# A change to a kernel

A Trainium2 kernel in raw Bass. Each change is traced through the code before it is run; then its result is given, and at the end why.

## The inputs

From the reference program:

~~~python
D_MODEL = 2048
BATCH = 1
SEQ = 256
DEPTH = 1
HEAD_DIM = 128
NSA_HEADS = 8
NSA_KV_HEADS = 2
NSA_GROUP = NSA_HEADS // NSA_KV_HEADS
CMP_BLOCK = 32
CMP_STRIDE = 16
SEL_BLOCK = 64
N_SEL = 16
WINDOW = 512
SEL_QUERY_BLOCK = 64
FORCE_BONUS = 1e4
DSA_HEADS = 8
KV_LATENT = 256
IDX_HEADS = 4
IDX_DIM = 64
DSA_TOPK_MAX = 256
QUERY_BLOCK = 128
GMLP_GROUPS = 8
GMLP_GROUP_DIM = 128
GMLP_WIDTH = GMLP_GROUPS * GMLP_GROUP_DIM
GMLP_CHUNK = 128
N_BRANCHES = 3
BRANCH_WIDTH = D_MODEL // 2
KV_COLS = NSA_KV_HEADS * HEAD_DIM
IN_SPLITS = (NSA_HEADS * HEAD_DIM,
             KV_COLS, KV_COLS,
             KV_COLS, KV_COLS,
             KV_COLS, KV_COLS,
             NSA_HEADS * 3,
             DSA_HEADS * HEAD_DIM,
             KV_LATENT,
             IDX_HEADS * IDX_DIM,
             IDX_DIM,
             IDX_HEADS,
             2 * GMLP_WIDTH,
             N_BRANCHES * D_MODEL)
IN_COLS = sum(IN_SPLITS)
N_GROUPS = 4
EXPERTS_PER_GROUP = 4
~~~

The reference program's inputs, by name, type and shape:

~~~text
x: float32 [1, 256, 2048]
w_in: float32 [1, 2048, 12380]
cmp_w1: float32 [1, 2, 4096, 128]
cmp_w2: float32 [1, 2, 128, 128]
cmp_pe: float32 [1, 2, 32, 128]
w_uk: float32 [1, 8, 256, 128]
w_uv: float32 [1, 8, 256, 128]
kv_norm_g: float32 [1, 256]
gmlp_ln_g: float32 [1, 1024]
gmlp_ln_b: float32 [1, 1024]
gmlp_w_s: float32 [1, 8, 128, 128]
gmlp_b_s: float32 [1, 8, 128]
w_branch: float32 [1, 3, 1024, 2048]
w_out: float32 [1, 2048, 2048]
ln1_g: float32 [1, 2048]
ln1_b: float32 [1, 2048]
router_group_w: float32 [1, 2048, 4]
router_group_b: float32 [1, 4]
router_expert_w: float32 [1, 2048, 16]
router_expert_b: float32 [1, 16]
expert_w_gate: float32 [1, 16, 2048, 512]
expert_w_up: float32 [1, 16, 2048, 512]
expert_w_down: float32 [1, 16, 512, 2048]
ln2_g: float32 [1, 2048]
ln2_b: float32 [1, 2048]
~~~

## The kernel

This version passes the check below. Parts that the changes do not touch are left out, as marked.

~~~python
from contextlib import ExitStack, contextmanager
import numpy as np
import concourse.bass as bass
from concourse import mybir
F32, F32R, I32 = mybir.dt.float32, mybir.dt.float32r, mybir.dt.int32
ALU, ACT, AX = mybir.AluOpType, mybir.ActivationFunctionType, mybir.AxisListType
P = 128
D = 2048
S = 256
T = S // P
KT = D // P
HEADS, KV, HD = 8, 2, 128
GROUP = HEADS // KV
# ... lines 14 to 24 left out
SLOTS = 64
# ... lines 26 to 36 left out
C_QB, C_CKV, C_QI, C_KI, C_UV, C_GM = 2584, 3608, 3864, 4120, 4188, 6236
# ... lines 38 to 42 left out
UNIT = 2048
RAW, SPLIT = 6, 2
QUADS = KT // 4
class Chain:
    def __init__(self, eng, sem):
        self.eng, self.sem, self.n, self.off = eng, sem, 0, 0
    def link(self, ins):
        self.n += 1
        ins.then_inc(self.sem, 1)
        self.eng.wait_ge(self.sem, self.off + self.n)
# ... lines 53 to 61 left out
def build(nc, A, out):
    offset = [1152]
    made = {}
    def at(name, off, shape, dt=F32):
        return nc.alloc_sbuf_tensor_at(name, shape, dt, offset=off)
    def sb(name, shape, dt=F32):
        size = -(-int(np.prod(shape[1:])) * 4 // 32) * 32
        off = offset[0]
        offset[0] += size
        assert offset[0] <= 229344, (name, offset[0])
        made[name] = off
        return at(name, off, shape, dt)
    with ExitStack() as ctx:
        def sem(name):
            return ctx.enter_context(nc.semaphore(name))
        w_in = A["w_in"][0]
        units = []
        def chunk_units(c0):
            for q in range(QUADS):
                src = w_in[q * 512:(q + 1) * 512, c0:c0 + 512].rearrange("(k p) n -> p k n", p=P)
# ... lines 82 to 92 left out
        w1u = len(units)
        for j in range(2):
            for q in range(2):
                src = A["cmp_w1"][0, j, q * 2048:(q + 1) * 2048, :].rearrange("(l p) m -> p l m", p=P)
                units.append((src, 16, P))
# ... lines 98 to 105 left out
        chunk("u1", C_UV + 512)
        U0 = len(units)
        NCH = len(chunks)
# ... lines 109 to 114 stand in the diff
        raw = sb("raw", [P, RAW, UNIT])
        whi = sb("whi", [P, SPLIT, UNIT], F32R)
        wlo = sb("wlo", [P, SPLIT, UNIT], F32R)
        xhi = sb("xhi", [P, KT, S], F32R)
        xlo = sb("xlo", [P, KT, S], F32R)
# ... lines 120 to 127 stand in the diff
        ident = sb("ident", [P, P])
        dist = sb("dist", [P, 3 * P])
        ddsa = sb("ddsa", [P, 3 * P])
        distc = sb("distc", [P, T, NC + 1])
        slopes = sb("slopes", [P, HEADS])
        rowok = sb("rowok", [P, 1])
        gall = sb("gall", [P, GROUP, 12])
        sm = sb("sm", [P, T, NSM])
        qst = sb("qst", [P, 2, S])
        sP = sb("sP", [P, 4, 3 * P])
        sC = sb("sC", [P, 2, T, CG])
        pT = sb("pT", [P, 4, 512])
        khT = sb("khT", [P, 2, S])
        vh = sb("vh", [P, 2, T, HD])
        wuk = sb("wuk", [P, 2, 2, HD])
        wuv = sb("wuv", [P, 2, 2, HD])
        sig = sb("sig", [P, T, 512])
# ... lines 145 to 215 left out
        before, ones = carve(1, "before", [P, P]), carve(1, "ones", [P, P])
# ... lines 217 to 228 left out
        gb, gbT = at("gb", made["cT"], [2 * QUADS, 512]), carve(1, "gbT", [P, 2 * KT])
        wrg, wre = at("wrg", made["ddsa"], [P, KT, NG]), at("wre", made["dist"], [P, KT, NE])
        nmr = carve(1, "nmr", [P, T])
        wc = carve(1, "wc", [P, 2])
        assert small[1] <= made["pT"] + 8192
        main = [ctx.enter_context(nc.psum_tensor(f"main{j}", [P, 2, 512], F32)) for j in range(2)]
        att = ctx.enter_context(nc.psum_tensor("att", [P, 4, 512], F32))
        def sems(names):
# ... lines 237 to 243 stand in the diff
        x_ps, x_hi, x_lo, consts, part_hi, part_lo = sems("x_ps x_hi x_lo consts part_hi part_lo")
        part_in = [sem(f"part_in{k}") for k in range(4)]
        gn_in, pe_in, pe_ps, pe_out, w2_in, kvg_in, late_in = sems("gn_in pe_in pe_ps pe_out w2_in kvg_in late_in")
# ... lines 247 to 251 left out
        q_st, s_ps, s_max, s_exp, s_scaled = sems("q_st s_ps s_max s_exp s_scaled")
        p_ps, p_out, o_ps, o_hi, att_free = sems("p_ps p_out o_ps o_hi att_free")
        uk_in = [sem(f"uk_in{j}") for j in range(4)]
# ... lines 255 to 263 left out
        mlanded = [sem(f"mlanded{j}") if shared[j] is None else landed[shared[j]] for j in range(NP)]
# ... lines 265 to 299 left out
        def first_units(sp, some):
            for r in some:
                if r < 4:
                    sp.wait_ge(unit_used, U1)
                elif r < 6:
                    sp.wait_ge(m_ps, 8)
                elif r < 6 + RAW:
                    sp.wait_ge(lo_done, U1 + 11 + r - 6)
                else:
                    sp.wait_ge(unit_used, U1 + 4 * QUADS - (1 if r < 8 + RAW else 0))
# ... lines 310 to 331 left out
        def moe_pe(pe, residual_T, route):
# ... lines 333 to 360 left out
            pe.matmul(main[1][:, 1, 0:T * NE], ones[:], flat, start=True, stop=True).then_inc(r_ps, 1)
# ... lines 362 to 369 left out
            def scatter(c, before):
                pe.wait_ge(y_lo, before * 4 + c + 1)
                for t in range(T):
# ... lines 373 to 377 left out
                    pe.matmul(main[1][:, n % 2, :], rows, ylo[:, c % 2, :], start=False, stop=True).then_inc(sc_ps, 1)
            def last_scatter(c, m):
                pe.wait_ge(y_out, 1 + c)
                for n in range(T * c, T * c + T):
                    t, cols = blocks[n]
# ... lines 383 to 386 left out
            def step(m, turns=None):
                fixed = m if turns is None else None
                def unit(r):
                    j, value = landed_value(r, fixed, turns)
                    return mraw[j], mlanded[j], value
                def gate_up(q):
                    pe.wait_ge(xg_out, 1 + q + m * 4)
                    for w in range(2):
                        for a in range(2):
                            _, landed_, value = unit(4 * q + 2 * w + a)
                            pe.wait_ge(landed_, value)
                        for kk in range(4):
                            k = 4 * q + kk
                            for a in range(2):
                                src = unit(4 * q + 2 * w + a)[0]
                                half = slice(a * SLOTS, (a + 1) * SLOTS)
# ... lines 403 to 438 left out
                if turns is not None and turns[0] == "last":
                    pe.wait_ge(ht_out, 2 + m * 2)
                    for c in range(4):
                        for a in range(2):
                            _, landed_, value = unit(4 * QUADS + 2 * c + a)
                            pe.wait_ge(landed_, value)
                        for f in range(DE // P):
                            for a in range(2):
                                src = unit(4 * QUADS + 2 * c + a)[0]
                                half = slice(a * SLOTS, (a + 1) * SLOTS)
# ... lines 449 to 455 left out
                for f in range(DE // P):
                    if f % 2 == 0:
                        pe.wait_ge(ht_out, 1 + f // 2 + m * 2)
                    for a in range(2):
                        _, landed_, value = unit(4 * QUADS + 2 * f + a)
                        pe.wait_ge(landed_, value)
                    for c in range(4):
                        for a in range(2):
                            src = unit(4 * QUADS + 2 * f + a)[0]
                            half = slice(a * SLOTS, (a + 1) * SLOTS)
# ... lines 466 to 478 left out
        def act_tail(act, copy_T):
            copy_T(2)
            act.wait_ge(lt_ps, 1)
            act.activation(lgT[:], att[:, 3, 0:S], ACT.Copy).then_inc(lt_out, 1)
            act.activation(warm[:, 0:1], rowok[:], ACT.Sqrt)
            for t in range(T):
                act.wait_ge(t_ps, 4 + t)
                act.activation(xT[:, :, t * P:(t + 1) * P], att[:, t, :].rearrange("p (k s) -> p k s", s=P),
                               ACT.Copy).then_inc(t_out, 1)
# ... lines 488 to 499 left out
            def pair_step(m, final):
# ... lines 501 to 510 left out
                for j in range(2):
                    cols = slice(j * 256, (j + 1) * 256)
# ... lines 513 to 543 left out
        def dve_moe(dve, ch):
# ... lines 545 to 626 left out
            def add(m, n, t, cols):
                dve.wait_ge(sc_ps, n + 1 + m * 8)
                dve.tensor_tensor(out_acc[:, t, cols], out_acc[:, t, cols], main[1][:, n % 2, :], ALU.add).then_inc(sc_free, 1)
            def gated(m):
                dve.wait_ge(wsl_out, 1 + m)
                for j in range(2):
                    cols = slice(j * 256, (j + 1) * 256)
# ... lines 634 to 644 left out
            def final_adds(m):
# ... lines 646 to 655 left out
                dve.tensor_scalar(bag[:, :, 1], bag[:, :, 1], EPS, None, ALU.add).then_inc(l2_var, 1)
            def start_sum():
# ... lines 658 to 660 left out
                for t in range(T):
                    for q in range(QUADS):
                        cols = slice(q * 512, (q + 1) * 512)
# ... lines 664 to 688 left out
            def second(n):
                t, cols = blocks[n]
                dve.wait_ge(centred, n + 1)
                dve.scalar_tensor_tensor(out_acc[:, t, cols], out_acc[:, t, cols], rstd[:, t:t + 1], l2b[:, cols], ALU.mult,
                                         ALU.add).then_inc(out_ok, 1)
# ... lines 694 to 702 left out
        def dve_tail(dve, link, lo_at, merged):
            def residual(c):
                if c == 0:
                    dve.wait_ge(xr_in, 64)
                if c < 3:
                    dve.wait_ge(unit_used, U1 + (c + 1) * QUADS)
                cols = slice(c * 512, (c + 1) * 512)
                for t in range(T):
                    if c == 3:
                        if t == 0:
                            dve.wait_ge(rt_ok, 1)
                        else:
                            dve.wait_ge(unit_used, U1 + 4 * QUADS)
# ... lines 716 to 730 left out
            for u in range(U1 + 2, U1 + 16):
# ... lines 732 to 736 left out
                if u == U1 + 12:
                    dve.wait_ge(gw_ok, 1)
                    dve.tensor_reduce(sums[:, 0, :], wr[:, :, 0:NG + NE].rearrange("p k n -> p n k"), AX.X, ALU.add)
                    dve.tensor_reduce(sums[:, 1, :], bw[:].rearrange("p k n -> p n k"), AX.X, ALU.add).then_inc(gs_ok, 1)
# ... lines 741 to 750 left out
            dve.tensor_scalar(bag[:, :, 1], bag[:, :, 1], EPS, None, ALU.add).then_inc(l1_var, 1)
# ... lines 752 to 762 left out
        def _(sp):
            def load_x(q):
                cols = slice(q * 512, (q + 1) * 512)
                sp.dma_start(xin[:, :, cols], A["x"][0].rearrange("(t p) d -> p t d", p=P)[:, :, cols]).then_inc(x_in[q], 16)
            def load(u, slot, src, k, n, turn=None):
                if turn is None:
                    if u >= RAW:
                        sp.wait_ge(lo_done, u - RAW + 1)
                else:
                    sp.wait_ge(lo_done, turn)
                width = src.shape[-1]
                sp.dma_start(view(raw, slot, k, n)[:, :, 0:width], src).then_inc(landed[slot], 16)
            load_x(0)
            for k in range(4):
                sp.dma_start(raw[:, 0, k * 512:(k + 1) * 512], w_in[k * P:(k + 1) * P, C_CKV:C_CKV + 512]).then_inc(part_in[k], 16)
# ... lines 778 to 788 left out
            for b, n in enumerate(BR):
                with sp.Fori(0, 4) as i:
                    for j in range(UB):
                        u = U0 + b * 4 * UB + j
                        if j < QUADS:
                            src = w_in[j * 512:(j + 1) * 512, bass.ds(C_GM + n * D + i * 512, 512)]
                        else:
                            q = j - QUADS
                            col = (i + 4) % 4 * 512
                            src = A["w_branch"][0, n, q * 512:(q + 1) * 512, bass.ds(col, 512)]
# ... lines 799 to 810 left out
            for c in range(4):
                for q in range(QUADS):
                    u = U1 + c * QUADS + q
                    if u == U1 + 4:
                        sp.wait_ge(unit_used, U1 - 2)
# ... lines 816 to 819 left out
                    src = A["w_out"][0, q * 512:(q + 1) * 512, c * 512:(c + 1) * 512]
                    load(u, u % RAW, src.rearrange("(k p) n -> p k n", p=P), 4, 512)
            moe_loads(sp)
            for n, (t, cols) in enumerate(blocks):
                sp.wait_ge(out_ok, n + 1)
                sp.dma_start(out[0, t * P:(t + 1) * P, cols], out_acc[:, t, cols]).then_inc(out_done, 16)
            sp.wait_ge(out_done, 16 * len(blocks))
        @block.gpsimd
        def _(pool):
# ... lines 829 to 843 left out
            for h in range(HEADS):
                pool.memset(slopes[:, h:h + 1], 2.0 ** (-8.0 * (h + 1) / HEADS)).then_inc(consts, 1)
# ... lines 846 to 859 left out
            for t in range(T):
                pool.wait_ge(v_nrm, t + 1)
                ch.link(pool.tensor_tensor(vt[:, t, :], vt[:, t, :], lng[:], ALU.mult))
                pool.tensor_tensor(vt[:, t, :], vt[:, t, :], lnb[:], ALU.add).then_inc(v_ok, 1)
            pool.wait_ge(step_free, 9)
# ... lines 865 to 883 left out
        def _(pe):
# ... lines 885 to 904 left out
            def tokens(o, k, t, bh, bl, start, stop, skip=False):
                cols = slice(t * P, (t + 1) * P)
                return mm3(o, xhi[:, k, cols], xlo[:, k, cols], bh, bl, start, stop, skip)
            def features(o, k, wh, wl, start, stop, skip=False):
# ... lines 909 to 914 stand in the diff
                    pe.wait_ge(chunk_out, c - 1)
                return main[c % 2], chunks[name][1]
            def feature_chunk(name, hook=None):
                ps, u0 = start_chunk(name)
                for q in range(QUADS):
                    u = u0 + q
                    unit_ready(u)
                    wh, wl = view(whi, u % SPLIT, 4, 512), view(wlo, u % SPLIT, 4, 512)
# ... lines 923 to 928 left out
                    ins.then_inc(unit_used, 1)
                    if hook:
                        hook(u)
            def mixed_chunk(name, f0, t0, hook=None):
                ps, u0 = start_chunk(name)
# ... lines 934 to 940 stand in the diff
                    for kk in range(4):
                        k = 4 * q + kk
                        if u == 0:
                            if kk % 2 == 0:
                                pe.wait_ge(x_lo, kk // 2 + 1)
                            if kk < 3:
# ... lines 947 to 952 stand in the diff
                                     k == 0 and m == 0, k == KT - 1, True)
                        for t in range(T):
                            ins = tokens(ps[:, 1, t * 256:(t + 1) * 256], k, t, wh[:, kk, t0:t0 + 256],
# ... lines 956 to 958 left out
                    ins.then_inc(unit_used, 1)
                    if hook:
                        hook(u)
            def token_chunk(name, hook=None):
                ps, u0 = start_chunk(name)
                for q in range(QUADS):
                    u = u0 + q
                    unit_ready(u)
                    wh, wl = view(whi, u % SPLIT, 4, 512), view(wlo, u % SPLIT, 4, 512)
# ... lines 968 to 971 left out
                    ins.then_inc(unit_used, 1)
# ... lines 973 to 982 left out
            ins.then_inc(unit_used, 1)
            def index_key(u):
                if u == chunks["kcvc"][1]:
                    pe.wait_ge(pe_in, 16)
                    pe.transpose(att[:, 2, 0:2 * CMP], pein[:], ident[0:2 * CMP, 0:2 * CMP]).then_inc(pe_ps, 1)
                    pe.wait_ge(chunk_out, 2)
# ... lines 989 to 1015 left out
                    ins.then_inc(c_ps, 1)
            mixed_chunk("slc", 0, 256, latent_T)
            for j, (xh, xl) in enumerate(((xpkh, xpkl), (xpvh, xpvl))):
# ... lines 1019 to 1027 stand in the diff
                                  wl[:, l:l + LB, :].rearrange("p l m -> p (l m)"), q == 0 and l == 0,
                                  q == 1 and l == 16 - LB)
                    ins.then_inc(unit_used, 1)
            def compress2(u):
# ... lines 1032 to 1068 left out
                                            vt[:, c, g * HD:(g + 1) * HD], wsT[:, g, :], start=True, stop=True,
                                            skip_group_check=True)
                    ins.then_inc(mix_ps, 1)
            feature_chunk("qb1", spatial)
# ... lines 1073 to 1079 stand in the diff
                        if nsa:
                            c0 = q * (CW + P)
                            pe.matmul(att[:, 2 * a, c0 + CW:c0 + CW + n], rows, ksT[:, a, 0:n], start=(q == 0), stop=True,
# ... lines 1083 to 1089 left out
            def transposes(n_done, nsa):
                pe.wait_ge(s_scaled, n_done)
                for a in range(2):
                    for s_ in range(2 if nsa else 1):
                        seg = 2 * a + s_ if nsa else a
# ... lines 1095 to 1099 left out
            def values(n_done, nsa):
                pe.wait_ge(p_out, n_done)
# ... lines 1102 to 1118 left out
            def latent_kv(i, n_done):
                for a in range(2):
                    pe.wait_ge(uk_in[2 * a], 16 * n_done)
                    pe.wait_ge(uk_in[2 * a + 1], 16 * n_done)
# ... lines 1123 to 1132 left out
            def merged(c):
                pe.wait_ge(step_free, 10 + c)
                for j in (2 * c, 2 * c + 1):
                    if j >= 4:
                        pe.wait_ge(m_lo, j - 3)
                    for kk in range(2):
                        for t in range(T):
                            k = 2 * j + kk
                            ins = pe.transpose(att[:, j % 4, (kk * T + t) * P:(kk * T + t + 1) * P],
                                               acc[:, t, k * P:(k + 1) * P], ident[:])
                    ins.then_inc(m_ps, 1)
            def step(b, i):
                ub, it = U0 + b * 4 * UB, 4 * b
                src = (o1, o2, o1)[b]
                g, y = NCH % 2, (NCH + 1) % 2
# ... lines 1148 to 1154 stand in the diff
                            pe.wait_ge(att_free, 9)
                    pe.wait_ge(lo_done, u + 1 + i * UB)
                    wh, wl = view(whi, u % SPLIT, 4, 512), view(wlo, u % SPLIT, 4, 512)
                    for kk in range(4):
                        for t in range(T):
                            if j < QUADS:
                                k = 4 * j + kk
                                ins = tokens(main[g][:, t, :], k, t, wh[:, kk, :], wl[:, kk, :], k == 0, k == KT - 1)
                            else:
                                k = 4 * (j - QUADS) + kk
                                cols = slice(t * P, (t + 1) * P)
                                ins = mm3(main[y][:, t, :], src[:, 0, k, cols], src[:, 1, k, cols],
                                          wh[:, kk, :], wl[:, kk, :], k == 0, k == HEADS - 1)
                    ins.then_inc(unit_used, 1)
# ... lines 1169 to 1204 left out
            def route(c):
                pe.wait_ge(t_out, c + 1)
                pe.wait_ge(gw_ok, 1)
                for kk in range(4):
                    ins = pe.matmul(att[kk * RC:(kk + 1) * RC, 3, 0:S], wr[:, 4 * c + kk, :], xT[:, kk, :], start=(c == 0),
# ... lines 1210 to 1216 stand in the diff
                    pe.wait_ge(out_free, c - 1)
                for q in range(QUADS):
                    u = U1 + c * QUADS + q
                    unit_ready(u)
                    if c == 0:
                        pe.wait_ge(m_lo, 2 * q + 2)
                    wh, wl = view(whi, u % SPLIT, 4, 512), view(wlo, u % SPLIT, 4, 512)
                    last_unit = u == U1 + 4 * QUADS - 1
                    for j in range(4 * T):
                        kk, t = (j % 4, j // 4) if last_unit else (j // T, j % T)
                        k = 4 * q + kk
                        cols = slice(t * P, (t + 1) * P)
                        ins = mm3(ps[:, t, :], mhi[:, k, cols], mlo[:, k, cols], wh[:, kk, :], wl[:, kk, :],
# ... lines 1230 to 1233 left out
                    ins.then_inc(unit_used, 1)
# ... lines 1235 to 1254 left out
        def _(act):
            act.dma_start(pein[:], A["cmp_pe"][0].rearrange("a l d -> (a l) d")).then_inc(pe_in, 16)
            def hi(u, slot, turn=None, n=UNIT, wait=None):
                turn = turn if turn is not None else u // RAW
                act.wait_ge(landed[slot], 16 * (turn + (1 if slot else 0)))
                if wait is not None:
                    act.wait_ge(unit_used, wait)
                act.activation(whi[:, u % SPLIT, 0:n], raw[:, slot, 0:n], ACT.Copy).then_inc(hi_done, 1)
# ... lines 1263 to 1268 stand in the diff
                act.wait_ge(unit_used, last(name) + 1)
                ps = main[c % 2]
                flat = lambda ap: ap.rearrange("p a b -> p (a b)")
                if name == "small":
                    act.activation(smT[0:NSM, :], ps[0:NSM, 0, 0:S], ACT.Copy).then_inc(chunk_out, 1)
                elif name == "ckv":
                    act.activation(flat(ctm[:]), ps[:, 1, :], ACT.Copy).then_inc(ach, 1)
                    act.activation(flat(qiT[:]), ps[:, 0, :], ACT.Copy).then_inc(chunk_out, 1)
                elif name == "kcvc":
                    act.activation(flat(kcT[:]), ps[:, 0, :], ACT.Copy)
                    act.activation(flat(vcT[:]), ps[:, 1, :], ACT.Copy).then_inc(chunk_out, 1)
                elif name in ("slc", "win"):
                    k_, v_ = (ksT[:], vs) if name == "slc" else (kwx[:, :, CW:], vw)
                    act.activation(k_, ps[:, 0, :].rearrange("p (a s) -> p a s", a=KV), ACT.Copy)
                    act.activation(flat(v_[:]), ps[:, 1, :], ACT.Copy).then_inc(chunk_out, 1)
                elif name[0] == "q":
                    dst = qaT if name[1] == "a" else qbT
                    for j in range(2):
                        h = int(name[2]) * 4 + j * 2
                        ins = act.activation(flat(dst[:, h:h + 2, :]), ps[:, j, :], ACT.Copy, scale=HD ** -0.5)
                    ins.then_inc(chunk_out, 1)
                elif name[0] == "v":
                    for t in range(T):
                        ins = act.activation(vt[:, t, int(name[1]) * 512:(int(name[1]) + 1) * 512], ps[:, t, :],
                                             ACT.Gelu_apprx_tanh)
                    ins.then_inc(chunk_out, 1)
                else:
# ... lines 1296 to 1302 stand in the diff
                    after[last(name) + 2] = (lambda name=name: evacuate(name))
            def extra(u):
                if u == 7:
                    act.wait_ge(pe_ps, 1)
                    act.activation(peT[:], att[:, 2, 0:2 * CMP], ACT.Copy).then_inc(pe_out, 1)
# ... lines 1308 to 1318 left out
                if u == 12:
                    for j, (a, b) in enumerate(((xpk, xpkh), (xpv, xpvh))):
                        act.wait_ge(xp_sum, j + 1)
                        act.activation(b[:], a[:], ACT.Copy).then_inc(xp_hi, 1)
                if u == last("slc") + 3:
                    act.wait_ge(c_ps, 1)
                    act.activation(cT[:].rearrange("p c s -> p (c s)"), att[:, 2, :], ACT.Copy).then_inc(c_out, 1)
                if u == w1u + 5:
                    act.wait_ge(unit_used, w1u + 4)
# ... lines 1328 to 1342 left out
                if u == last("win") + 2:
                    act.wait_ge(cc_ps, 1)
                    act.activation(kwx[:, :, 0:NC], att[:, 3, 0:KV * NC].rearrange("p (a n) -> p a n", a=KV),
                                   ACT.Copy).then_inc(cc_out, 1)
# ... lines 1347 to 1350 left out
                if u == last("win") + 3:
                    for j in range(2):
                        act.wait_ge(ws_ps, j + 1)
                        act.activation(wsT[:, 4 * j:4 * j + 4, :].rearrange("p g t -> p (g t)"), att[:, j, :],
                                       ACT.Copy).then_inc(ws_out, 1)
# ... lines 1356 to 1358 left out
            def x_part(j):
                act.wait_ge(x_ps, j + 1)
                act.activation(xhi[:, 2 * j:2 * j + 2, :].rearrange("p k s -> p (k s)"),
                               att[:, j % 4, :], ACT.Copy).then_inc(x_hi, 1)
            def first_part(k):
# ... lines 1364 to 1369 stand in the diff
            for k in range(1, 4):
                first_part(k)
            x_part(2)
            x_part(3)
            for u in range(1, U0):
# ... lines 1375 to 1380 left out
                    act.dma_start(kvg[:], A["kv_norm_g"].to_broadcast([P, LAT])).then_inc(kvg_in, 16)
                    act.dma_start(ws[:], A["gmlp_w_s"][0].rearrange("g t s -> t g s")).then_inc(ws_in, 16)
                if u in after:
# ... lines 1384 to 1389 stand in the diff
            act.activation(o1[:, 0].rearrange("p h s -> p (h s)"), mixt[:].rearrange("p g s -> p (g s)"),
                           ACT.Copy).then_inc(oc_hi, 1)
            def exps(i, n_done, nsa):
                act.wait_ge(s_max, n_done)
                for a in range(2):
                    for s_ in range(2 if nsa else 1):
                        seg = 2 * a + s_ if nsa else a
# ... lines 1397 to 1400 left out
                        if nsa:
# ... lines 1402 to 1405 left out
            def merged(c):
                for j in (2 * c, 2 * c + 1):
                    act.wait_ge(m_ps, j + 1)
# ... lines 1409 to 1419 stand in the diff
                        act.dma_start(wuv[:, a], A["w_uv"][0, bass.ds(4 * a + i, 1)].rearrange("a (c p) d -> p (a c) d", p=P)).then_inc(uk_in[2 * a + 1], 16)
                for j in range(UB):
                    u = U0 + b * 4 * UB + j + 2
                    hi(u, u % RAW, turn=u // RAW + i * (UB // RAW), wait=u - 1 + i * UB)
                    if b == 0:
                        if j == 1:
                            exps(i, 1 + i, True)
                        if j == 3:
                            act.wait_ge(p_ps, 1 + i)
                            act.activation(pT[:, :, 0:3 * P], att[:, :, 0:3 * P], ACT.Copy)
                            act.activation(pT[:, 0, 3 * P:4 * P], att[:, 0, 3 * P:4 * P], ACT.Copy).then_inc(p_out, 1)
                    if b == 1:
                        if j == 0:
                            act.wait_ge(kv_ps, 1 + i)
                            act.activation(khT[:].rearrange("p a s -> p (a s)"), att[:, 2, :], ACT.Copy).then_inc(kh_out, 1)
                        if j == 1:
                            exps(i, 5 + i, False)
                        if j == 3:
                            act.wait_ge(p_ps, 5 + i)
                            act.activation(pT[:, 0:2, 0:3 * P], att[:, 0:2, 0:3 * P], ACT.Copy).then_inc(p_out, 1)
                    if b < 2 and j == 4:
                        act.wait_ge(o_ps, 4 * b + 1 + i)
                        for a in range(2):
# ... lines 1443 to 1448 stand in the diff
                            ins = act.activation(sig[:, t, :], main[NCH % 2][:, t, :], ACT.Sigmoid)
                        ins.then_inc(chunk_out, 1)
                    if b == 2 and isinstance(i, int) and 1 <= j < 4:
# ... lines 1452 to 1456 left out
            def copy_T(c):
                act.wait_ge(t_ps, c + 1)
                act.activation(xT[:].rearrange("p k s -> p (k s)"), att[:, 0:2, :].rearrange("p a s -> p (a s)"),
                               ACT.Copy).then_inc(t_out, 1)
            for u in range(U1 + 2, U1 + 16):
# ... lines 1462 to 1466 left out
                if u == U1 + QUADS + 3:
                    act.wait_ge(gb_ps, 1)
                    act.activation(gbT[:].rearrange("p (a q k) -> p a q k", a=2, k=4),
                                   att[:, 2, 0:2 * KT].rearrange("p (k a q) -> p a q k", k=4, a=2),
                                   ACT.Copy).then_inc(gb_out, 1)
            act_tail(act, copy_T)
        @block.vector
        def _(dve):
            ch = Chain(dve, dch)
            link = ch.link
            def lo(u, slot, value, n=UNIT):
                dve.wait_ge(hi_done, value)
# ... lines 1479 to 1484 stand in the diff
            def top_rounds(n):
                for _ in range(n):
                    for q in range(T):
                        link(dve.max(top8[:, q, :], qseg(score, q)))
                        link(dve.match_replace(qseg(score, q), top8[:, q, :], qseg(score, q), TAKEN))
            def extra(u):
# ... lines 1491 to 1509 left out
                if u == 8:
                    dve.wait_ge(c_ssq, 2)
                    dve.tensor_scalar(ssq[:], ssq[:], 1.0 / LAT, EPS, ALU.mult, ALU.add).then_inc(c_var, 1)
# ... lines 1513 to 1532 left out
                if u == 11:
                    dve.wait_ge(chunk_out, 3)
# ... lines 1535 to 1543 left out
                if u == 13:
                    for j, (a, b, c) in enumerate(((xpk, xpkh, xpkl), (xpv, xpvh, xpvl))):
                        dve.wait_ge(xp_hi, j + 1)
                        dve.tensor_tensor(c[:], a[:], b[:].bitcast(F32), ALU.subtract).then_inc(xp_lo, 1)
# ... lines 1548 to 1555 left out
                if u == last("v1") + 3:
                    dve.wait_ge(chunk_out, chunks["v1"][0] + 1)
# ... lines 1558 to 1564 left out
                    dve.tensor_scalar(bag[:, :, 1], bag[:, :, 1], EPS, None, ALU.add).then_inc(v_var, 1)
# ... lines 1566 to 1580 left out
                if u == last("u0") + 3:
                    dve.wait_ge(att_free, 1)
                    dve.wait_ge(chunk_out, chunks["u0"][0] + 1)
                    dve.tensor_tensor(mixt[:, 0:4, :], mixt[:, 0:4, :], uT[:, 0:4, :], ALU.mult).then_inc(mix_u, 1)
            def x_part(j):
                dve.wait_ge(x_hi, j + 1)
                dst = (slice(None), slice(2 * j, 2 * j + 2))
                dve.tensor_tensor(xlo[dst].rearrange("p k s -> p (k s)"), att[:, j % 4, :],
                                  xhi[dst].rearrange("p k s -> p (k s)").bitcast(F32), ALU.subtract).then_inc(x_lo, 1)
            def first_part(k):
                if k < 3:
                    dve.wait_ge(part_hi, k + 1)
                else:
                    dve.wait_ge(hi_done, 1)
                cols = slice(k * 512, (k + 1) * 512)
                ins = dve.tensor_tensor(wlo[:, 0, cols], raw[:, 0, cols], whi[:, 0, cols].bitcast(F32), ALU.subtract)
                ins.then_inc(part_lo if k < 3 else lo_done, 1)
# ... lines 1598 to 1604 left out
            for u in range(1, U0):
                lo_at(u)
                if u < 3:
                    x_part(2 * u + 2)
# ... lines 1609 to 1615 stand in the diff
            dve.tensor_tensor(o1[:, 1].rearrange("p h s -> p (h s)"), mixt[:].rearrange("p g s -> p (g s)"),
                              o1[:, 0].rearrange("p h s -> p (h s)").bitcast(F32), ALU.subtract).then_inc(step_free, 1)
            def softmax_in(i, n_done, nsa):
                dve.wait_ge(s_ps, n_done)
                dd = dist if nsa else ddsa
                for a in range(2):
                    sl = slopes[:, bass.ds(4 * a + i, 1)]
                    for q in range(T):
                        if nsa:
# ... lines 1625 to 1641 left out
            def softmax_out(i, n_done, nsa):
                dve.wait_ge(s_exp, n_done)
# ... lines 1644 to 1649 left out
                for a in range(2):
                    for s_ in range(2 if nsa else 1):
                        seg = 2 * a + s_ if nsa else a
# ... lines 1653 to 1656 left out
                        if nsa:
# ... lines 1658 to 1660 left out
            def merged(c):
                for j in (2 * c, 2 * c + 1):
                    dve.wait_ge(m_hi, j + 1)
                    dst = (slice(None), slice(2 * j, 2 * j + 2))
# ... lines 1665 to 1672 stand in the diff
                            softmax_in(i, 1 + i, True)
                        if j == 1:
                            softmax_out(i, 1 + i, True)
# ... lines 1676 to 1682 left out
                    if b < 2 and j == 4:
                        dve.wait_ge(o_hi, 4 * b + 1 + i)
                        dst = (o2, o1)[b]
                        for a in range(2):
# ... lines 1687 to 1702 stand in the diff
                with ch.loop(4 if b < 2 else 3, (3, 3, 1)[b]) as i:
                    step(b, i)
            step(2, 3)
# ... lines 1706 to 1725 left out
~~~

## The check

Each version is built for the chip and then run in the instruction-level simulator with its race detector on. The run must end, and the outputs must be finite and agree with the reference within bounds. A version can fail by a data race, a semaphore race, a deadlock, NaN or inf, wrong values, a read of memory that it has not written, or a refusal by the build. The simulator fills memory that was never written with NaN and refuses most reads of bytes that still belong to an earlier tile.

## Change 1, to the kernel above

~~~diff
--- before.py
+++ after.py
@@ -109,6 +109,7 @@
         UB = QUADS + 2
         BR = [2, 0, 1]
         U1 = U0 + NB * 4 * UB
+        HALVED = [1, *range(w1u, w1u + 5)]
         assert UB % RAW == 0 and UB % SPLIT == 0
         def last(name):
             return chunks[name][1] + (QUADS - 1 if name != "small" else 0)
@@ -120,8 +121,9 @@
         acc = sb("acc", [P, T, D])
         o1 = sb("o1", [P, 2, HEADS, S], F32R)
         o2 = sb("o2", [P, 2, HEADS, S], F32R)
-        qaT = sb("qaT", [P, HEADS, S])
-        qbT = sb("qbT", [P, HEADS, S])
+        qall = sb("qaT", [P, 2 * HEADS, S])
+        made["qbT"] = made["qaT"] + HEADS * S * 4
+        qaT, qbT = qall[:, 0:HEADS, :], qall[:, HEADS:, :]
         ksT, kwx = sb("ksT", [P, KV, S]), sb("kwx", [P, KV, CW + S])
         vs, vw = sb("vs", [P, T, KV * HD]), sb("vw", [P, T, KV * HD])
         cT = sb("cT", [P, LAT // P, S])
@@ -237,7 +239,7 @@
             return (sem(n) for n in names.split())
         landed = [sem(f"landed{j}") for j in range(RAW)]
         hi_done, lo_done, unit_used = sems("hi_done lo_done unit_used")
-        chunk_out = sem("chunk_out")
+        chunk_out, u1_out = sem("chunk_out"), sem("u1_out")
         step_free = sem("step_free")
         pch, ach, dch = sems("pch ach dch")
         x_in = [sem(f"x_in{q}") for q in range(QUADS)]
@@ -909,6 +911,11 @@
                 return mm3(o, wh, wl, xhi[:, k, :], xlo[:, k, :], start, stop, skip)
             def unit_ready(u):
                 pe.wait_ge(lo_done, u + 1)
+            def half_ready(u, half):
+                if half == 0 and u in HALVED:
+                    pe.wait_ge(part_lo, 4 + HALVED.index(u))
+                else:
+                    unit_ready(u)
             def start_chunk(name):
                 c = chunks[name][0]
                 if c >= 2:
@@ -934,7 +941,7 @@
                 for q in range(QUADS):
                     u = u0 + q
                     if u:
-                        unit_ready(u)
+                        half_ready(u, 0)
                     if u and name == "ckv":
                         pe.wait_ge(x_lo, 2 * q + 2)
                     wh, wl = view(whi, u % SPLIT, 4, 512), view(wlo, u % SPLIT, 4, 512)
@@ -947,6 +954,8 @@
                                 pe.wait_ge(part_lo, kk + 1)
                             else:
                                 unit_ready(0)
+                        if kk == 2 and u in HALVED:
+                            half_ready(u, 1)
                         for m in range(2):
                             c = f0 + m * P
                             features(ps[:, 0, m * S:(m + 1) * S], k, wh[:, kk, c:c + P], wl[:, kk, c:c + P],
@@ -1019,9 +1028,10 @@
                 pe.wait_ge(xp_lo, j + 1)
                 for q in range(2):
                     u = w1u + 2 * j + q
-                    unit_ready(u)
                     wh, wl = view(whi, u % SPLIT, 16, P), view(wlo, u % SPLIT, 16, P)
                     for l in range(0, 16, LB):
+                        if l % 8 == 0:
+                            half_ready(u, l // 8)
                         cols = slice((q * 16 + l) * KV * NC, (q * 16 + l + LB) * KV * NC)
                         ins = mm3(att[0:LB * KV * NC, 3 - 2 * j, :], xh[:, cols], xl[:, cols],
                                   wh[:, l:l + LB, :].rearrange("p l m -> p (l m)"),
@@ -1073,7 +1083,7 @@
             feature_chunk("u0")
             feature_chunk("u1")
             def scores(n_done, nsa):
-                pe.wait_ge(q_st, n_done)
+                pe.wait_ge(q_st, n_done + (0 if nsa else 1))
                 for a in range(2):
                     for q in range(T):
                         n, rows = (q + 1) * P, qst[:, a, q * P:(q + 1) * P]
@@ -1148,7 +1158,7 @@
                 for j in range(UB):
                     u = ub + j
                     if j == 0:
-                        pe.wait_ge(chunk_out, NCH + it + i)
+                        pe.wait_ge(chunk_out, NCH - 1 + it + i)
                     if j == QUADS:
                         pe.wait_ge(step_free, 1 + it + i)
                         if b == 2:
@@ -1210,7 +1220,7 @@
                                     stop=(c == 2), skip_group_check=True)
                 if c == 2:
                     ins.then_inc(lt_ps, 1)
-            pe.wait_ge(chunk_out, NCH + 12)
+            pe.wait_ge(chunk_out, NCH + 11)
             for c in range(4):
                 ps = main[(NCH + c) % 2]
                 if c >= 2:
@@ -1263,6 +1273,13 @@
             def hi_at(u):
                 if u == SMALL:
                     act.wait_ge(gn_in, 16)
+                if u in HALVED:
+                    act.wait_ge(landed[u % RAW], 16 * (u // RAW + 1))
+                    if u >= SPLIT:
+                        act.wait_ge(unit_used, u - SPLIT + 1)
+                    for cols, done in ((slice(0, UNIT // 2), part_hi), (slice(UNIT // 2, UNIT), hi_done)):
+                        act.activation(whi[:, u % SPLIT, cols], raw[:, u % RAW, cols], ACT.Copy).then_inc(done, 1)
+                    return
                 hi(u, u % RAW, n=(KT * NSM if u == SMALL else UNIT), wait=u - SPLIT + 1 if u >= SPLIT else None)
             def evacuate(name):
                 c, u0 = chunks[name]
@@ -1296,7 +1313,7 @@
                     for j in range(2):
                         g = int(name[1]) * 4 + j * 2
                         ins = act.activation(flat(uT[:, g:g + 2, :]), ps[:, j, :], ACT.Gelu_apprx_tanh)
-                    ins.then_inc(chunk_out, 1)
+                    ins.then_inc(u1_out if name == "u1" else chunk_out, 1)
             after = {}
             for name in chunks:
                 if name != "u1":
@@ -1364,6 +1381,12 @@
                 act.wait_ge(part_in[k], 16)
                 ins = act.activation(whi[:, 0, k * 512:(k + 1) * 512], raw[:, 0, k * 512:(k + 1) * 512], ACT.Copy)
                 ins.then_inc(part_hi if k < 3 else hi_done, 1)
+            def queries(h):
+                for a in range(2):
+                    src = qall[:, GROUP * a + h, :] if isinstance(h, int) else \
+                        qall[:, bass.ds(h + GROUP * a, 1), :].rearrange("p a s -> p (a s)")
+                    ins = act.activation(qst[:, a, :], src, ACT.Copy)
+                ins.then_inc(q_st, 1)
             x_part(0)
             first_part(0)
             x_part(1)
@@ -1384,6 +1407,7 @@
                     after[u]()
                 extra(u)
             hi_at(U0)
+            queries(0)
             evacuate("u1")
             hi_at(U0 + 1)
             act.wait_ge(mix_u, 2)
@@ -1409,11 +1433,9 @@
                     act.activation(mhi[:, 2 * j:2 * j + 2, :].rearrange("p k s -> p (k s)"), att[:, j % 4, :],
                                    ACT.Copy).then_inc(m_hi, 1)
             def step(b, i):
-                if b < 2:
-                    for a in range(2):
-                        ins = act.activation(qst[:, a, :], (qaT, qbT)[b][:, bass.ds(4 * a + i, 1), :].rearrange("p a s -> p (a s)"),
-                                             ACT.Copy)
-                    ins.then_inc(q_st, 1)
+                if b == 1:
+                    act.wait_ge(q_st, 1 + GROUP + i)
+                    queries(2 * GROUP + i)
                 if b == 1:
                     for a in range(2):
                         act.dma_start(wuk[:, a], A["w_uk"][0, bass.ds(4 * a + i, 1)].rearrange("a (c p) d -> p (a c) d", p=P)).then_inc(uk_in[2 * a], 16)
@@ -1443,6 +1465,8 @@
                             ins = act.activation((o2, o1)[b][:, 0, bass.ds(4 * a + i, 1), :].rearrange("p a s -> p (a s)"),
                                                  att[:, a, 0:S], ACT.Copy)
                         ins.then_inc(o_hi, 1)
+                    if b == 0 and j == 4:
+                        queries(i + 1)
                     if j == 3:
                         act.wait_ge(step_free, 4 * b + 1 + i)
                         for t in range(T):
@@ -1479,6 +1503,13 @@
                 dve.tensor_tensor(wlo[:, u % SPLIT, 0:n], raw[:, slot, 0:n], whi[:, u % SPLIT, 0:n].bitcast(F32),
                                   ALU.subtract).then_inc(lo_done, 1)
             def lo_at(u):
+                if u in HALVED:
+                    for cols, made_, value, done in ((slice(0, UNIT // 2), part_hi, 4 + HALVED.index(u), part_lo),
+                                                     (slice(UNIT // 2, UNIT), hi_done, u + 1, lo_done)):
+                        dve.wait_ge(made_, value)
+                        dve.tensor_tensor(wlo[:, u % SPLIT, cols], raw[:, u % RAW, cols], whi[:, u % SPLIT, cols].bitcast(F32),
+                                          ALU.subtract).then_inc(done, 1)
+                    return
                 lo(u, u % RAW, u + 1, KT * NSM if u == SMALL else UNIT)
             def qseg(tensor, q):
                 return tensor[:, P:3 * P] if q else tensor[:, 0:P]
@@ -1609,7 +1640,7 @@
                     x_part(2 * u + 3)
                 extra(u)
             lo_at(U0)
-            dve.wait_ge(chunk_out, NCH)
+            dve.wait_ge(u1_out, 1)
             dve.tensor_tensor(mixt[:, 4:8, :], mixt[:, 4:8, :], uT[:, 4:8, :], ALU.mult).then_inc(mix_u, 1)
             lo_at(U0 + 1)
             dve.wait_ge(oc_hi, 1)
@@ -1665,8 +1696,20 @@
                     dve.tensor_tensor(mlo[dst].rearrange("p k s -> p (k s)"), att[:, j % 4, :],
                                       mhi[dst].rearrange("p k s -> p (k s)").bitcast(F32), ALU.subtract).then_inc(m_lo, 1)
             def step(b, i):
+                def update(u):
+                    dve.wait_ge(chunk_out, NCH + 4 * b + i)
+                    dve.wait_ge(unit_used, u - 1 + i * UB)
+                    a_ = acc[:, :, bass.ds(i * 512, 512)]
+                    y = main[(NCH + 1) % 2]
+                    if b == 0:
+                        dve.tensor_tensor(a_, sig[:], y[:], ALU.mult).then_inc(step_free, 1)
+                    else:
+                        link(dve.tensor_tensor(sig[:], sig[:], y[:], ALU.mult))
+                        dve.tensor_tensor(a_, a_, sig[:], ALU.add).then_inc(step_free, 1)
                 for j in range(UB):
                     u = U0 + b * 4 * UB + j + 2
+                    if j == 5 and isinstance(i, int):
+                        update(u)
                     lo(u, u % RAW, u + 1 + i * UB)
                     if b == 0:
                         if j == 0:
@@ -1687,16 +1730,8 @@
                             ins = dve.tensor_tensor(dst[:, 1, bass.ds(4 * a + i, 1), :].rearrange("p a s -> p (a s)"), att[:, a, 0:S],
                                                     dst[:, 0, bass.ds(4 * a + i, 1), :].rearrange("p a s -> p (a s)").bitcast(F32), ALU.subtract)
                         ins.then_inc(att_free, 1)
-                    if j == 5:
-                        dve.wait_ge(chunk_out, NCH + 1 + 4 * b + i)
-                        dve.wait_ge(unit_used, u - 1 + i * UB)
-                        a_ = acc[:, :, bass.ds(i * 512, 512)]
-                        y = main[(NCH + 1) % 2]
-                        if b == 0:
-                            dve.tensor_tensor(a_, sig[:], y[:], ALU.mult).then_inc(step_free, 1)
-                        else:
-                            link(dve.tensor_tensor(sig[:], sig[:], y[:], ALU.mult))
-                            dve.tensor_tensor(a_, a_, sig[:], ALU.add).then_inc(step_free, 1)
+                    if j == 5 and not isinstance(i, int):
+                        update(u)
                     if b == 2 and isinstance(i, int) and 1 <= j < 4:
                         merged(j - 1)
             for b in range(NB):
~~~

### Trace

1. The hunks, in order.
   - `HALVED` = unit 1 and `w1u..w1u+4`.
   - `qall` replaces two tensors; `made["qbT"]` is set by hand.
   - New semaphore `u1_out`.
   - PE `half_ready`, used in `mixed_chunk` (`kk` 0 and 2) and in the compress loop (`l % 8 == 0`), on `part_lo`.
   - PE `scores` waits `q_st` one higher for DSA.
   - PE step and output waits on `chunk_out` drop by one.
   - ACT `hi_at` halves the copy, on `part_hi` then `hi_done`. The `u1` evacuation signals `u1_out`.
   - ACT `queries(h)` fills `qst` before `evacuate("u1")`, at `j == 4` of b=0, and at the start of each b=1 step.
   - DVE `lo_at` halves the subtract; the u1 product waits `u1_out`.
   - DVE `update` comes before `lo` at j=5 when `i` is a Python int.

2. `HALVED` and the landed counts. The old `hi` waits `16 * (turn + (1 if slot else 0))`, since unit 0 signals `part_in`, not `landed[0]`. The new branch waits `16 * (u // RAW + 1)`. Would a halved unit in slot 0 hang? The value of `w1u` is needed, and lines 82 to 92 are out. PE order is ckv (0..3), small, kcvc, slc, then the w1 loop. `index_key` waits `chunk_out` 2 at kcvc's first unit, and DVE waits `chunk_out` 3 at u=11, after ACT's evacuation at `last + 2`. That fits ckv 0..3, small 4, kcvc 5..8 (evacuated at 10), slc 9..12, `w1u` = 13. A `w1u` of 9 would deadlock the passing code, because `xp_lo` comes only at u=13. So the halved units are 1 and 13..17, slots 1 and 1..5. Unit 13 waits 16*3 on `landed[1]`, after units 1, 7 and 13. Slot 0 holds 12 and 18, both outside the range, so the count closes.

3. The half counts. `first_part` raises `part_hi` and `part_lo` to 3 and its last quarter raises `hi_done` and `lo_done` to 1. Unit 1: `part_hi` 4, `hi_done` 2, `part_lo` 4, `lo_done` 2. PE waits `4 + HALVED.index(1)` = 4. Unit 13: index 1, value 5. Unit 17: index 5, value 9. DVE's second half waits `hi_done` `u + 1`. Each semaphore has one incrementing engine.

4. Do halves match the data? 1024 elements are `kk` 0,1 of a 4 x 512 view, and `l` 0..7 of a 16 x 128 view. The compress output is a full 512-column bank from `LB * 128` columns, so `LB` = 4, and `l % 8 == 0` hits 0 and 8. Unit 0 is untouched by `kk == 2 and u in HALVED`. Whatever consumes unit 17, a plain `unit_ready` is only stricter.

5. Buffer reuse. ACT waits `unit_used, u - SPLIT + 1` before its first half, so `whi` is free. DVE's first half follows `part_hi`, so `wlo` is free too. The raw slot is reloaded on `lo_done`, raised by the second DVE half. The Trainium skill calls the VectorE queue strict FIFO, and its first half comes before in that queue.

6. `qall`. 16*256*4 = 16384 bytes, the same as two tensors of 8192, and `made["qbT"]` is the old offset. Rows 0..7 are `qaT`, rows 8..15 `qbT`. The writers keep `dst[:, h:h + 2, :]`, still in place.

7. `queries` indices. Prologue h=0: rows 0, 4. b=0, i=0: `queries(1)` gives 1, 5. i=2: 3, 7. i=3: `queries(4)` gives rows 4 and 8, an unneeded pair, in bounds and already written. b=1: `2 * GROUP + i` gives 8+i and 12+i, up to 11 and 15. These are the right DSA heads.

8. `q_st` counts. Prologue 1, b=0 brings 2..5, b=1 brings 6..9. PE NSA waits 1+i, DSA waits (5+i)+1 = 6..9. ACT's own wait is `1 + GROUP + i` = 5..8, already raised before each b=1 refill. Can DSA read the surplus pair? No: it waits 6.

9. Overwrite of `qst` while PE reads it? At `j == 4` ACT first passes `act.wait_ge(o_ps, 4 * b + 1 + i)`. The Trainium skill states that matmuls start and complete in program order, so the scores feeding that output are done. The same wait in the preceding step covers b=1 with i >= 1, and for b=1, i=0 the surplus pair has no reader.

10. `queries(0)` now precedes the `mix_u` wait, so `q_st` 1 comes sooner. Could scores hit `att` banks still read by the gMLP mix? DVE waits `att_free` 1 in `extra(last("u0") + 3)` = U0-2, and does `lo_at(U0)` later. PE's first step unit waits `lo_done` U0+1, so that read is over if the scores sit after the unit wait. Their call site is in left-out lines, but the `chunk_out` wait now at NCH-1 also follows u0's evacuation. Does prologue scratch share the `qst` bytes? Lines 145 to 215 are out; no printed line shows such an alias.

11. `chunk_out`. Without u1 the prologue reaches NCH-1. The first step writes `main[NCH % 2]`, last used by chunk NCH-2 (u0), whose evacuation is count NCH-1: it matches. Chunk u1 is in the other main tensor, guarded at j=QUADS by `step_free` 1. That increment follows `oc_hi`, which follows `mix_u` 2, which follows `u1_out`. The PE write and the u1 read use different PSUM tensors, hence no bank collision.

12. Later steps: step n raises `chunk_out` to NCH+n at its sigmoid. Step n+1 on PE waits NCH+n, DVE `update` waits `NCH + 4 * b + i`, and the output phase waits NCH+11 after twelve steps. All are exact. `start_chunk("u1")` needs only NCH-2.

13. `update` ahead of `lo` happens only in step(2,3). There u = U0+48+7, and the wait is u-1+18 = U0+72 = U1, all units of the final step. Does PE need the postponed `lo` (unit U1+1) for that? No: it needs `lo_done` U1 only, given by j <= 3. The sigmoid at ACT j=3 comes before ACT's j=5. `merged(0..2)` needs `step_free` 10..12, raised earlier. There is no cycle, and the single `link` of the step stays.

14. ACT prologue order: `hi_at(U0)` waits `unit_used` U0-1, then `queries(0)` waits for nothing, then u1's evacuation waits `unit_used` U0. PE needs only `lo_done` U0 for u1, so no deadlock.

15. Weighing: no printed line yields a fault. The riskiest new access is the early refill of `qst`, closed by `act.wait_ge(o_ps, 4 * b + 1 + i)`. The landed count is next, closed by slots 1..5. What remains uncertain is a scratch alias of `qst` and an unseen wait on the old `chunk_out` count. The forecast is a pass.

Verdict before the run: it passes the check (chance of passing: 84 in 100).

### Result

The version passed the check.

## Why change 1 passed

A near version read memory that it had not written, or went out of bounds:

~~~text
RuntimeError: Attempt to read data for sbuf tensor qall_59 (id: 16) accessed memory that's potentially conflicting with
  - qaT_57 (line 66, 
~~~

From that version to this one:

~~~diff
--- before.py
+++ after.py
@@ -122,8 +122,7 @@
         o1 = sb("o1", [P, 2, HEADS, S], F32R)
         o2 = sb("o2", [P, 2, HEADS, S], F32R)
-        qaT = sb("qaT", [P, HEADS, S])
-        qbT = sb("qbT", [P, HEADS, S])
-        qall = at("qall", made["qaT"], [P, 2 * HEADS, S])
-        assert made["qbT"] == made["qaT"] + 8192
+        qall = sb("qaT", [P, 2 * HEADS, S])
+        made["qbT"] = made["qaT"] + HEADS * S * 4
+        qaT, qbT = qall[:, 0:HEADS, :], qall[:, HEADS:, :]
         ksT, kwx = sb("ksT", [P, KV, S]), sb("kwx", [P, KV, CW + S])
         vs, vw = sb("vs", [P, T, KV * HD]), sb("vw", [P, T, KV * HD])
@@ -1436,4 +1435,5 @@
             def step(b, i):
                 if b == 1:
+                    act.wait_ge(q_st, 1 + GROUP + i)
                     queries(2 * GROUP + i)
                 if b == 1:
~~~

The query buffer was the easiest place to break this change. ScalarE evacuations still write through `dst = qaT if name[1] == "a" else qbT`, while `queries` now reads `qall[:, GROUP * a + h, :]`.

The near version kept two tensors from `sb` and laid `qall` over them with `at("qall", made["qaT"], [P, 2 * HEADS, S])`. The bytes were the right ones: its own assertion put `qbT` 8192 bytes on, and 8 x 256 x 4 = 8192. Even so, the run stopped on a read of `qall_59` that conflicts with `qaT_57`. The rule comes from the message and the description of the check: most reads through one tensor are refused while the bytes belong to another. The message is cut off and names no instruction. The first such read is likely `queries(0)`.

The passing version allocates one tensor, `qall = sb("qaT", [P, 2 * HEADS, S])`, and takes `qaT, qbT = qall[:, 0:HEADS, :], qall[:, HEADS:, :]`. Writer and reader therefore share one owner. Setting `made["qbT"]` by hand keeps the old offset of 8192 bytes after `made["qaT"]`. The diff also adds `act.wait_ge(q_st, 1 + GROUP + i)` before the b=1 refill. The message does not concern that line, and no run shows what its absence alone would do.

Overwriting `qst` while PE may still read it is held by `act.wait_ge(o_ps, 4 * b + 1 + i)`. The surplus fill has no reader, so at b=1, i=0 the added `q_st` wait for 5 is the printed line that puts its completion before the refill. DSA scores wait for `q_st` 6 to 9, past the surplus fill.

On a chip. No chip run of this version is shown, and a pass in the simulator leaves that open.

The trace in hindsight. The forecast was right. Step 6 touched the deciding place but closed it mainly on size and offset. It noted that writers keep `dst`, yet never asked whether the bytes would be read under the tensor that wrote them, and step 15 ranked the `qst` refill above it. Steps 8, 9, 11 and 12 close the other risks with counts that recompute correctly: `q_st` reaches 9, and `chunk_out` ends at NCH+11. No count in them is found false. Step 8 does call ACT's own `q_st` wait "already raised", which at b=1, i=0 holds only in the sense that the surplus fill was issued earlier: the count rises when the fill completes, and step 8 does not say that the wait orders two writes of `qst`.

Step 2's `w1u` = 13 was inferred from hooks, because the unit list is left out. Step 10's call site of the scores and the scratch aliases also rested on left-out lines. For this simulator run, the pass settles the doubts about an alias of `qst` and a stale `chunk_out` wait.

To carry over. When a change reads existing buffers through a new wider name, check that the writers use views of that same allocation. Equal offsets are not enough: this checker refuses most reads through a second tensor while the bytes still belong to the first. Placing a second tensor on old bytes is not itself refused, as `at("gb", made["cT"], [2 * QUADS, 512])` in the passing kernel shows.
